# Suffix sums of the prompt attention moved to split float32r operands, and weight loads released and awaited by quarter instead of by half

A Trainium2 kernel in raw Bass, reviewed for correctness before it was run.

## The reference

~~~python
import jax, jax.numpy as jnp
from jax import lax
import numpy as np
D_MODEL = 2048
BATCH = 1
SEQ = 256
DEPTH = 1
DEC_BATCH = 8
DEC_SEQ = 1
PAST_LEN = 256
PAGE_SIZE = 128
N_META = 16
SB_HEADS = 16
SB_HEAD_DIM = 64
D_ATTN = SB_HEADS * SB_HEAD_DIM
SB_SCALE = SB_HEAD_DIM ** -0.5
SB_BIAS_INIT = -7.0
Q_BLOCK = 128
D_CONV = D_MODEL // 2
CONV_WIDTH = 31
PEER_HEADS = 8
PEER_N_KEYS = 128
PEER_N_EXPERTS = PEER_N_KEYS * PEER_N_KEYS
PEER_QUERY_DIM = 256
PEER_HALF = PEER_QUERY_DIM // 2
PEER_TOPK = 16
PEER_TOKEN_CHUNK = 128
IN_COLS = 3 * D_ATTN + 2 * D_CONV + 2 * D_MODEL
SPLITS = (D_ATTN, 2 * D_ATTN, 3 * D_ATTN, 3 * D_ATTN + 2 * D_CONV, 3 * D_ATTN + 2 * D_CONV + D_MODEL)
RMS_EPS = 1e-6
LN_EPS = 1e-5
kernel_name = "hybrid_stickbreak_conformer_peer_step"
def rmsnorm(x, g):
    xf = x.astype(jnp.float32)
    y = xf * lax.rsqrt(jnp.mean(xf * xf, axis=-1, keepdims=True) + RMS_EPS)
    return (y * g.astype(jnp.float32)).astype(x.dtype)
def layernorm(x, g, b):
    xf = x.astype(jnp.float32)
    mu = jnp.mean(xf, axis=-1, keepdims=True)
    var = jnp.mean(jnp.square(xf - mu), axis=-1, keepdims=True)
    y = (xf - mu) * lax.rsqrt(var + LN_EPS)
    return (y * g.astype(jnp.float32) + b.astype(jnp.float32)).astype(x.dtype)
def split_projection(h, w_in):
    bsz, t = h.shape[0], h.shape[1]
    proj = jnp.einsum('btd,dc->btc', h, w_in)
    q, k, v, glu_in, gate_a, gate_c = jnp.split(proj, SPLITS, axis=-1)
    conv_in = glu_in[..., :D_CONV] * jax.nn.sigmoid(glu_in[..., D_CONV:])
    def heads(z):
        return z.reshape(bsz, t, SB_HEADS, SB_HEAD_DIM)
    return heads(q), heads(k), heads(v), conv_in, gate_a, gate_c
def stick_breaking(q, k, v, bias, q_pos, k_pos):
    z = jnp.einsum('bqhd,bshd->bhqs', q, k).astype(jnp.float32) * SB_SCALE
    z = z + bias.astype(jnp.float32)[None, :, None, None]
    visible = (k_pos[None, :] < q_pos[:, None])[None, None]
    log_1m = jnp.where(visible, jax.nn.log_sigmoid(-z), 0.0)
    tail = lax.cumsum(log_1m, axis=3, reverse=True) - log_1m
    a = jnp.where(visible, jnp.exp(jax.nn.log_sigmoid(z) + tail), 0.0)
    o = jnp.einsum('bhqs,bshd->bqhd', a.astype(v.dtype), v)
    return o.reshape(o.shape[0], o.shape[1], D_ATTN)
def sb_prompt(q, k, v, bias):
    bsz, t = q.shape[0], q.shape[1]
    n_blocks = (t - N_META) // Q_BLOCK
    key_pos = jnp.arange(t, dtype=jnp.int32)
    meta_pos = jnp.arange(N_META, dtype=jnp.int32)
    meta_out = stick_breaking(q[:, :N_META], k[:, :N_META], v[:, :N_META], bias, meta_pos, meta_pos)
    def block(b):
        start = N_META + b * Q_BLOCK
        qb = lax.dynamic_slice_in_dim(q, start, Q_BLOCK, axis=1)
        return stick_breaking(qb, k, v, bias, start + jnp.arange(Q_BLOCK, dtype=jnp.int32), key_pos)
    blocks = lax.map(block, jnp.arange(n_blocks, dtype=jnp.int32))
    real = jnp.moveaxis(blocks, 0, 1).reshape(bsz, n_blocks * Q_BLOCK, D_ATTN)
    return jnp.concatenate([meta_out, real], axis=1)
def conv_branch(padded, w_dw, b_dw, ln_g, ln_b):
    y = lax.conv_general_dilated(padded, w_dw[:, None, :], window_strides=(1,), padding='VALID',
                                 dimension_numbers=('NWC', 'WIO', 'NWC'), feature_group_count=D_CONV)
    y = y + b_dw
    return jax.nn.silu(layernorm(y, ln_g, ln_b))
def peer_ffn(h, w_query, sub_keys, expert_u, expert_v):
    shape = h.shape
    flat = h.reshape(-1, shape[-1])
    n = flat.shape[0]
    n_chunks = -(-n // PEER_TOKEN_CHUNK)
    flat = jnp.pad(flat, ((0, n_chunks * PEER_TOKEN_CHUNK - n), (0, 0)))
    def chunk(hc):
        qry = (hc @ w_query).reshape(-1, PEER_HEADS, 2, PEER_HALF)
        s = jnp.einsum('chpk,pnk->chpn', qry, sub_keys).astype(jnp.float32)
        s1, i1 = lax.top_k(s[:, :, 0], PEER_TOPK)
        s2, i2 = lax.top_k(s[:, :, 1], PEER_TOPK)
        cand_s = (s1[..., :, None] + s2[..., None, :]).reshape(-1, PEER_HEADS, PEER_TOPK * PEER_TOPK)
        cand_i = (i1[..., :, None] * PEER_N_KEYS + i2[..., None, :]).reshape(-1, PEER_HEADS, PEER_TOPK * PEER_TOPK)
        top_s, pos = lax.top_k(cand_s, PEER_TOPK)
        idx = jnp.take_along_axis(cand_i, pos, axis=-1)
        gate = jax.nn.softmax(top_s, axis=-1).astype(hc.dtype)
        act = jax.nn.gelu(jnp.einsum('cd,chkd->chk', hc, expert_u[idx]))
        return jnp.einsum('chk,chkd->cd', gate * act, expert_v[idx])
    out = lax.map(chunk, flat.reshape(n_chunks, PEER_TOKEN_CHUNK, shape[-1]))
    return out.reshape(-1, shape[-1])[:n].reshape(shape)
def layer_tail(x, attn, conv_act, gate_a, gate_c, w_pa, w_pc, w_o, g_ffn, w_query, sub_keys, expert_u, expert_v):
    branch_a = jnp.einsum('bta,ad->btd', attn, w_pa)
    branch_c = jnp.einsum('btc,cd->btd', conv_act, w_pc)
    mixed = jax.nn.sigmoid(gate_a) * branch_a + jax.nn.sigmoid(gate_c) * branch_c
    x = x + jnp.einsum('btd,de->bte', mixed, w_o)
    return x + peer_ffn(rmsnorm(x, g_ffn), w_query, sub_keys, expert_u, expert_v)
def setup_inputs(seed: int = 0) -> dict:
    key = jax.random.key(seed)
    ks = jax.random.split(key, 24)
    n_pages = PAST_LEN // PAGE_SIZE
    n_used = DEC_BATCH * n_pages
    n_pool = n_used + (n_used + 3) // 4
    f32 = jnp.float32
    def nrm(k, shape, scale):
        return jax.random.normal(k, shape, f32) * scale
    page_table = jax.random.permutation(ks[0], n_pool)[:n_used].reshape(DEC_BATCH, n_pages).astype(jnp.int32)
    return {
        'x_prompt': nrm(ks[1], (BATCH, SEQ, D_MODEL), 1.0),
        'x_sample': nrm(ks[2], (DEC_BATCH, DEC_SEQ, D_MODEL), 1.0),
        'cache_k': nrm(ks[3], (DEPTH, n_pool, PAGE_SIZE, SB_HEADS, SB_HEAD_DIM), 1.0),
        'cache_v': nrm(ks[4], (DEPTH, n_pool, PAGE_SIZE, SB_HEADS, SB_HEAD_DIM), 1.0),
        'state_conv': nrm(ks[5], (DEPTH, DEC_BATCH, CONV_WIDTH - 1, D_CONV), 0.5),
        'page_table': page_table,
        'meta_tokens': nrm(ks[6], (N_META, D_MODEL), 1.0),
        'norm_mix_g': 1.0 + nrm(ks[7], (DEPTH, D_MODEL), 0.02),
        'w_in': nrm(ks[8], (DEPTH, D_MODEL, IN_COLS), D_MODEL ** -0.5),
        'sb_bias': SB_BIAS_INIT + nrm(ks[22], (DEPTH, SB_HEADS), 0.1),
        'w_dw': nrm(ks[9], (DEPTH, CONV_WIDTH, D_CONV), CONV_WIDTH ** -0.5),
        'b_dw': nrm(ks[10], (DEPTH, D_CONV), 0.02),
        'conv_ln_g': 1.0 + nrm(ks[11], (DEPTH, D_CONV), 0.02),
        'conv_ln_b': nrm(ks[12], (DEPTH, D_CONV), 0.02),
        'w_branch_attn': nrm(ks[13], (DEPTH, D_ATTN, D_MODEL), D_ATTN ** -0.5),
        'w_branch_conv': nrm(ks[14], (DEPTH, D_CONV, D_MODEL), D_CONV ** -0.5),
        'w_out': nrm(ks[15], (DEPTH, D_MODEL, D_MODEL), D_MODEL ** -0.5),
        'norm_ffn_g': 1.0 + nrm(ks[16], (DEPTH, D_MODEL), 0.02),
        'w_query': nrm(ks[17], (DEPTH, D_MODEL, PEER_HEADS * PEER_QUERY_DIM), D_MODEL ** -0.5),
        'sub_keys': nrm(ks[18], (DEPTH, 2, PEER_N_KEYS, PEER_HALF), PEER_HALF ** -0.5),
        'expert_u': nrm(ks[19], (DEPTH, PEER_N_EXPERTS, D_MODEL), D_MODEL ** -0.5),
        'expert_v': nrm(ks[20], (DEPTH, PEER_N_EXPERTS, D_MODEL), 0.5 * PEER_HEADS ** -0.5),
        'norm_final_g': 1.0 + nrm(ks[21], (D_MODEL,), 0.02),
    }
def reference(x_prompt, x_sample, cache_k, cache_v, state_conv, page_table, meta_tokens, norm_mix_g, w_in,
              sb_bias, w_dw, b_dw, conv_ln_g, conv_ln_b, w_branch_attn, w_branch_conv, w_out, norm_ffn_g, w_query,
              sub_keys, expert_u, expert_v, norm_final_g):
    bsz = x_prompt.shape[0]
    dec_b, dec_s = x_sample.shape[0], x_sample.shape[1]
    past_len = page_table.shape[1] * cache_k.shape[2]
    meta = jnp.broadcast_to(meta_tokens[None].astype(x_prompt.dtype), (bsz, N_META, D_MODEL))
    xp = jnp.concatenate([meta, x_prompt], axis=1)
    xs = x_sample
    q_pos_s = past_len + jnp.arange(dec_s, dtype=jnp.int32)
    k_pos_s = jnp.arange(past_len + dec_s, dtype=jnp.int32)
    k_p_list, v_p_list, c_p_list, k_s_list, v_s_list, c_s_list = [], [], [], [], [], []
    for l in range(DEPTH):
        h = rmsnorm(xp, norm_mix_g[l])
        q, k, v, conv_in, gate_a, gate_c = split_projection(h, w_in[l])
        attn = sb_prompt(q, k, v, sb_bias[l])
        padded = jnp.concatenate([jnp.zeros((bsz, CONV_WIDTH - 1, D_CONV), conv_in.dtype), conv_in], axis=1)
        conv_act = conv_branch(padded, w_dw[l], b_dw[l], conv_ln_g[l], conv_ln_b[l])
        xp = layer_tail(xp, attn, conv_act, gate_a, gate_c, w_branch_attn[l], w_branch_conv[l], w_out[l],
                        norm_ffn_g[l], w_query[l], sub_keys[l], expert_u[l], expert_v[l])
        k_p_list.append(k)
        v_p_list.append(v)
        c_p_list.append(padded[:, -(CONV_WIDTH - 1):])
        hs = rmsnorm(xs, norm_mix_g[l])
        q_s, k_s, v_s, conv_in_s, gate_a_s, gate_c_s = split_projection(hs, w_in[l])
        k_past = cache_k[l][page_table].reshape(dec_b, past_len, SB_HEADS, SB_HEAD_DIM)
        v_past = cache_v[l][page_table].reshape(dec_b, past_len, SB_HEADS, SB_HEAD_DIM)
        k_all = jnp.concatenate([k_past, k_s], axis=1)
        v_all = jnp.concatenate([v_past, v_s], axis=1)
        attn_s = stick_breaking(q_s, k_all, v_all, sb_bias[l], q_pos_s, k_pos_s)
        padded_s = jnp.concatenate([state_conv[l].astype(conv_in_s.dtype), conv_in_s], axis=1)
        conv_act_s = conv_branch(padded_s, w_dw[l], b_dw[l], conv_ln_g[l], conv_ln_b[l])
        xs = layer_tail(xs, attn_s, conv_act_s, gate_a_s, gate_c_s, w_branch_attn[l], w_branch_conv[l], w_out[l],
                        norm_ffn_g[l], w_query[l], sub_keys[l], expert_u[l], expert_v[l])
        k_s_list.append(k_s)
        v_s_list.append(v_s)
        c_s_list.append(padded_s[:, -(CONV_WIDTH - 1):])
    y_prompt = rmsnorm(xp, norm_final_g)[:, N_META:]
    y_sample = rmsnorm(xs, norm_final_g)
    k_prompt = jnp.stack(k_p_list)
    v_prompt = jnp.stack(v_p_list)
    conv_prompt = jnp.stack(c_p_list)
    k_sample = jnp.stack(k_s_list)
    v_sample = jnp.stack(v_s_list)
    conv_sample = jnp.stack(c_s_list)
    return (y_prompt, y_sample, k_prompt, v_prompt, conv_prompt, k_sample, v_sample, conv_sample)
_drawn_inputs = setup_inputs
def setup_inputs(seed=0):
    import zlib
    import numpy as np
    out = dict(_drawn_inputs(seed))
    spreads = {}
    factors = {'cache_k': 3.058,
     'cache_v': 2.873,
     'sb_bias': 8.0,
     'b_dw': 3.749,
     'conv_ln_g': 4.952,
     'conv_ln_b': 5.439,
     'w_branch_attn': 2.854,
     'norm_ffn_g': 4.301,
     'norm_final_g': 2.759}
    for name, (base, spread) in spreads.items():
        noise = np.random.default_rng([zlib.crc32(name.encode()), seed]).standard_normal(out[name].shape)
        drawn = base * np.exp(spread * noise) if base else spread * noise
        out[name] = __import__('jax').numpy.asarray(drawn.astype(out[name].dtype))
    for name, factor in factors.items():
        out[name] = (out[name] * factor).astype(out[name].dtype)
    return out
~~~

## The kernel before

This version passed the check below.

Parts that the change does not touch are left out, as marked.

~~~python
from contextlib import ExitStack
import concourse.bass as bass
from concourse import mybir
F32 = mybir.dt.float32
F32R = mybir.dt.float32r
U32 = mybir.dt.uint32
I32 = mybir.dt.int32
ACT = mybir.ActivationFunctionType
ALU = mybir.AluOpType
AX_X = mybir.AxisListType.X
P = 128
D = 2048
KD = D // P
SEQ, DEC, META = 256, 8, 16
LIVE = SEQ + DEC
NT = LIVE + META
HEADS, HD = 16, 64
DA = HEADS * HD
KA = DA // P
DC = 1024
KC = DC // P
TAPS = 31
PAGES = 2
PH, PK = 8, 16
NK = 128
RMS_EPS, LN_EPS = 1e-6, 1e-5
HALF = 8
QT = HALF // 2
RAW, SPLIT = 4, 4
AHEAD = 3
T_IN, T_BR, T_OUT, T_QRY = 72, 16, 16, 16
PAIR_ATT = 24
PAIR_Q, PAIR_V, PAIR_GLU, PAIR_IN = 4, 12, 20, T_IN // 2
PAIR_BR = PAIR_IN + T_BR // 2
PAIR_OUT = PAIR_BR + T_OUT // 2
PAIR_QRY = PAIR_OUT + T_QRY // 2
PAIR_U = PAIR_QRY + NK // 2
HEAD_SPLITS = 28
DEC_PAIRS = 3
SPARE_TILE = 80
GT = 4
TG = 32
TD = LIVE - TG
PARTS = P // TG
TT = 3
NEG_BIG = -3.0e38
MASKED = -1.0e30
# ... lines 48 to 55 left out
def program(nc, ctx, weights, xT, gains, u_tiles, expert_v, v_rows, cache_k, cache_v, stateT, page_table, sb_bias,
# ... lines 57 to 94 left out
    X = 38400
# ... lines 96 to 98 left out
    Y = X + 33792
# ... lines 100 to 107 left out
    Z = at["tmp"]
    h = [place("h_hi", Z, [P, KD, NT], F32R), place("h_lo", Z + 17920, [P, KD, NT], F32R)]
    PADC = TAPS - 1
# ... lines 111 to 120 left out
    ed = place("ed", at["zd"], [P, DEC, PAGES, HEADS])
    sd = place("sd", at["ed"], [P, DEC, PAGES, HEADS])
    assert at["sd"] <= X + 11 * 1056 and at["qb1"] <= X + 16 * 1056
    ring = place("ring", X + 16 * 1056, [P, 4, DA])
    assert at["ring"] <= Y
    GH = 4
    ZW, ZM = GH * 384, 256
    z = place("z", Y, [P, ZW + ZM])
    e = place("e", at["z"], [P, ZW + ZM])
    vn = place("vn", at["e"], [P, 2, 2, P])
    vb = place("vb", at["vn"], [GH * META, 2, P])
    assert at["vb"] <= at["x"]
    sp_ = place("sp_", at["stn"], [P, ZW + ZM])
    kvbd = place("kvbd", at["sp_"], [P, 2 * KA, GH * META])
    selb = place("selb", at["kvbd"], [P, 7 * META])
    tri16 = place("tri16", at["selb"], [GH * META, GH * META])
    m16 = place("m16", at["tri16"], [GH * META, GH])
    bm4 = place("bm4", at["m16"], [GH * META, HEADS // GH, GH])
    bm = place("bm", at["bm4"], [GH * META, HEADS // GH])
    heads8 = place("heads8", at["bm"], [P, 2, 2, 2])
    sel = place("sel", at["heads8"], [P, 2, 2])
    mk16 = place("mk16", at["sel"], [P, HEADS])
    assert at["mk16"] <= 212800
    epad = place("epad", at["stn"], [P, DEC * PAGES, 32])
    vm = [place("vm0", at["epad"], [P, DA]), place("vm1", at["z"], [P, DA])]
    assert at["vm0"] <= at["sp_"] and at["vm1"] <= at["e"]
    QK = at["attn"]
    at_p = [place("at_hi", QK, [P, KA, LIVE], F32R), place("at_lo", QK + 8448, [P, KA, LIVE], F32R)]
    cv_p = [place("cv_hi", QK + 16896, [P, KC, LIVE], F32R), place("cv_lo", QK + 25344, [P, KC, LIVE], F32R)]
    mx = [place("mx_hi", QK + 33792, [P, KD, LIVE], F32R), place("mx_lo", QK + 50688, [P, KD, LIVE], F32R)]
    t2 = place("t2", at["mx_lo"], [P, 2, LIVE])
    W2 = Y + 110592
    work2 = place("work2", W2, [P, 4, LIVE])
    acc2 = place("acc2", at["work2"], [P, LIVE])
    rstd2 = place("rstd2", at["acc2"], [P, LIVE])
    root2 = place("root2", at["rstd2"], [P, LIVE])
    tmp2 = place("tmp2", at["root2"], [P, LIVE])
    raw2 = [place("raw2_hi", QK, [P, KD, LIVE], F32R), place("raw2_lo", QK + 16896, [P, KD, LIVE], F32R)]
    W = place("W", Y, [P, NK, TD])
# ... lines 160 to 176 left out
    RT = 2
# ... lines 178 to 201 left out
    half_sum = place("half_sum", at["x2"], [P, HALF, LIVE])
    assert at["half_sum"] <= at["fin_r"]
    gat = [place(f"gat{b}", at["fin_r"] + 4096 * b, [P, HALF * P]) for b in range(2)]
    assert at["gat1"] <= Y
    ps = ctx.enter_context(nc.psum_tensor("ps", [P, 8, 512], F32))
    u_dram = nc.dram_tensor("u_spill", [NK, P, LIVE], F32, kind="Internal").ap()
    u_rows = u_dram.rearrange("n p (t o) -> (n p t) o", o=1)
    g_dram = nc.dram_tensor("g_spill", [TG, 3, PH * PK], F32, kind="Internal").ap()
    q_dram = nc.dram_tensor("q_spill", [DEC, DA], F32, kind="Internal").ap()
    x2_dram = nc.dram_tensor("x2_spill", [P, KD, LIVE], F32, kind="Internal").ap()
    def sem(name):
        return ctx.enter_context(nc.semaphore(name))
    raw_in = [sem(f"raw_in{s}") for s in range(RAW)]
    hi_done, lo_done, mm_done = sem("hi_done"), sem("lo_done"), sem("mm_done")
    tile_free = [sem("tile_free0"), sem("tile_free1")]
    vec_step = sem("vec_step")
    act_step = sem("act_step")
    steps = {"vec": 0, "act": 0}
    def vchain(ins):
        steps["vec"] += 1
        ins.then_inc(vec_step, 1)
    def vwait(dve):
        dve.wait_ge(vec_step, steps["vec"])
    a_halves = weights
    def load_half(sp, c, s, src):
        sp.wait_ge(hi_done, 2 * c + 2)
        sp.wait_ge(lo_done, 2 * c + 2)
        sp.dma_start(raw[:, s].rearrange("p a b -> p (a b)"), src).then_inc(raw_in[s], 16)
    def raw_quarter(k):
        return raw[:, k // 2 % RAW, QT * (k % 2):QT * (k % 2) + QT]
    def split_hi(act, q0, k):
        act.wait_ge(raw_in[k // 2 % RAW], 2 * q0 + 16 * (k // (2 * RAW)) + 16)
        act.wait_ge(mm_done, q0 + k + 1)
        nc.scalar.copy(hi[k % SPLIT][:], raw_quarter(k)).then_inc(hi_done, 1)
    def split_lo(dve, q0, k):
        dve.wait_ge(hi_done, q0 + k + 2 * RAW + 1)
        dve.wait_ge(mm_done, q0 + k + 1)
        nc.vector.tensor_tensor(lo[k % SPLIT][:], raw_quarter(k), hi[k % SPLIT][:].bitcast(F32),
                                ALU.subtract).then_inc(lo_done, 1)
    def tile_done(eng, i, b):
        eng.wait_ge(mm_done, 8 * i + 4 * b + 4 + SPLIT)
    def quarter_products(pe, q0, k, out, rhs, first, n, start, stop):
        pe.wait_ge(hi_done, q0 + k + 2 * RAW + 1)
        for j in range(QT):
            a = hi[k % SPLIT][:, j]
            pe.matmul(out, a, rhs[0][:, first + j, 0:n], start=start and j == 0, stop=False)
            pe.matmul(out, a, rhs[1][:, first + j, 0:n], start=False, stop=False)
        pe.wait_ge(lo_done, q0 + k + 2 * RAW + 1)
        for j in range(QT):
            m = pe.matmul(out, lo[k % SPLIT][:, j], rhs[0][:, first + j, 0:n], start=False,
                          stop=stop and j == QT - 1)
        m.then_inc(mm_done, 1)
    def pe_tile(pe, i, b, rhs, n, bank=None):
        for r in range(4):
            quarter_products(pe, 8 * i, 4 * b + r, ps[:, b if bank is None else bank, 0:n], rhs, QT * r, n,
                             r == 0, r == 3)
    def pe_pairs(pe, first, last, rhs, n):
        with pe.Fori(first, last) as i:
            for b in range(2):
                pe.wait_ge(tile_free[b], i + 1)
                pe_tile(pe, i, b, rhs, n)
    def four(split, eng, i, b):
        for k in range(4 * b + AHEAD, 4 * b + AHEAD + 4):
            split(eng, 8 * i, k)
    def act_pairs(act, first, last, even, odd):
        with act.Fori(first, last) as i:
            for b, read in ((0, even), (1, odd)):
# ... lines 269 to 274 left out
    CALL = (None, 0, KC, KC + KD)
    CALL_N = KD
# ... lines 277 to 282 left out
    def pe_sum(pe, total, call, tiles, n):
        pe.wait_ge(sq_used, call + tiles)
        pe.matmul(ps[:, 7, 0:n], ones[:], total[:, 0:n], start=True, stop=True).then_inc(sum_ready, 1)
    def act_root(act, rt, nth, dim, e, n, at_bank=7):
        act.wait_ge(sum_ready, nth)
        nc.scalar.activation(rt[:, 0:n], ps[:, at_bank, 0:n], ACT.Sqrt, bias=eps[:, e:e + 1],
                             scale=1.0 / dim).then_inc(root_ready, 1)
    def dve_rstd(dve, n, rt, rs, tp, nth, dim, e, at_bank=7):
# ... lines 291 to 301 left out
        vwait(dve)
    def norm_scaled(src, slots, s, j, g, rs, n):
        nc.vector.scalar_tensor_tensor(out=slots[:, s, 0:n], in0=src[:, j, 0:n],
                                       scalar=gain[:, g, j:j + 1] if isinstance(j, int) else gain[:, g, bass.ds(j, 1)],
                                       in1=rs[:, 0:n], op0=ALU.mult, op1=ALU.mult).then_inc(norm_ready, 1)
    def norm_hi_part(act, parts, slots, s, j, count, n):
        act.wait_ge(norm_ready, count + 1)
        nc.scalar.copy(parts[0][:, j, 0:n], slots[:, s, 0:n]).then_inc(norm_hi, 1)
    def norm_lo_part(dve, parts, slots, s, j, count, n):
        dve.wait_ge(norm_hi, count + 1)
        nc.vector.tensor_tensor(parts[1][:, j, 0:n], slots[:, s, 0:n], parts[0][:, j, 0:n].bitcast(F32),
                                ALU.subtract).then_inc(norm_lo, 1)
    def pe_tile_follow(pe, i, b, rhs, n, ready, count):
        for r in range(4):
            pe.wait_ge(ready, count + QT * (r + 1))
            quarter_products(pe, 8 * i, 4 * b + r, ps[:, b, 0:n], rhs, QT * r, n, r == 0, r == 3)
    x_in = [sem(f"x_in{c}") for c in range(4)]
# ... lines 319 to 322 left out
    rows_ready, part_ready, out_done, kv_done = sem("rows_ready"), sem("part_ready"), sem("out_done"), sem("kv_done")
    conv_done, tap_done = sem("conv_done"), sem("tap_done")
    page_in = [sem(f"page_in{s}") for s in range(4)]
    page_used, zd_done, q_tr, q8_done = sem("page_used"), sem("zd_done"), sem("q_tr"), sem("q8_done")
    q_out_dram, pick_done, epad_zero = sem("q_out_dram"), sem("pick_done"), sem("epad_zero")
    qb_in = [sem("qb_in0"), sem("qb_in1")]
    vm_ready, dec_out = sem("vm_ready"), sem("dec_out")
    d_act, d_vec, d_pe, d_vec2 = sem("d_act"), sem("d_vec"), sem("d_pe"), sem("d_vec2")
    bd_made, bd_ready, at_hi, at_lo = sem("bd_made"), sem("bd_ready"), sem("at_hi"), sem("at_lo")
    vt_ready, vn_ready, z_ready, zm_ready = sem("vt_ready"), sem("vn_ready"), sem("z_ready"), sem("zm_ready")
    last_ready = sem("last_ready")
    z_kept, z_masked, abs_done, e_done = sem("z_kept"), sem("z_masked"), sem("abs_done"), sem("e_done")
    ln_done, sp_ready, t_ready, tm_ready = sem("ln_done"), sem("sp_ready"), sem("t_ready"), sem("tm_ready")
    t_added, a_ready, o_ready, o_done = sem("t_added"), sem("a_ready"), sem("o_ready"), sem("o_done")
    act_go, pe_go, dve_go = sem("act_go"), sem("pe_go"), sem("dve_go")
    NG = HEADS // GH
    NP = DEC * PAGES
    NORM_AT = [1, 2, 3, 4, 5, 6, 8, 9, 10, 12, 13, 14, 16, 17, 19, 20]
    def norm_at(step):
        return NORM_AT.index(step) if step in NORM_AT else None
    GATE_TILES = 2 * (PAIR_IN - PAIR_GLU)
    PAIR_K = PAIR_Q + 1
    PAIR_SOFT = PAIR_K + DEC
    PAIR_PAGES = PAIR_SOFT + 2
    Z_AFTER = [-1, 7, 15, 23]
    T_AFTER = [4, 12, 20, 28]
    O_AFTER = [6, 14, 22, 30]
    TAPS_LEFT = KC * (TAPS - 1)
    def slot(i):
        return 2 * (i % 2) + i // 2
    def main_of(t, i):
        return t[:, 256 * slot(i):256 * slot(i) + 256]
    def last_of(t, i):
        return t[:, 1024 + P * slot(i):1024 + P * slot(i) + P]
    def main_bank(i):
        return ps[:, 2 + i % 2, 256 * (i // 2):256 * (i // 2) + 256]
    def last_bank(i):
        return ps[:, 4, P * slot(i):P * slot(i) + P]
    def taps_of(t):
        return range(TAPS_LEFT * t // GATE_TILES, TAPS_LEFT * (t + 1) // GATE_TILES)
    with nc.Block() as block:
        @block.sync
        def _(sp):
            sp.dma_start(gain[:], gains).then_inc(gain_in, 16)
            for c in range(4):
                sp.dma_start(x[:, QT * c:QT * c + QT], xT[:, QT * c:QT * c + QT]).then_inc(x_in[c], 16)
                sp.dma_start(raw[:, c].rearrange("p a b -> p (a b)"), a_halves[c]).then_inc(raw_in[c], 16)
            for t, src in ((dw, w_dwT), (cvec, conv_vecs), (bias, sb_bias), (pages, page_table)):
                sp.dma_start(t[:], src).then_inc(vec_in, 16)
            sp.dma_start(st[:, 0:KC * DEC * PADC], stateT.rearrange("p j b t -> p (j b t)")).then_inc(vec_in, 16)
            def stream(first, last):
                with sp.Fori(first, last) as i:
                    for s in range(RAW):
                        load_half(sp, 4 * i + s, s, a_halves[4 * i + s])
            stream(1, PAIR_V + 2)
            for b in range(2):
                sp.wait_ge(tile_free[b], PAIR_V + 1)
            sp.dma_start(kvT.rearrange("(j p) t -> p j t", p=P), qkv[:, KA:3 * KA, :]).then_inc(kv_done, 16)
            stream(PAIR_V + 2, PAIR_GLU + 2)
            sp.wait_ge(conv_done, 3 * KC)
# ... lines 383 to 389 left out
        def _(pool):
# ... lines 391 to 395 left out
            nc.gpsimd.memset(ident[:], 0.0).then_inc(const_ready, 1)
            nc.gpsimd.memset(neg_tri[:], -1.0).then_inc(const_ready, 1)
            nc.gpsimd.memset(mask[:], 1.0).then_inc(const_ready, 1)
            nc.gpsimd.memset(neg_ones[:], -1.0).then_inc(const_ready, 1)
            nc.gpsimd.memset(pen[:], 0.0).then_inc(const_ready, 1)
            for j in range(KC):
# ... lines 402 to 411 left out
            nc.gpsimd.iota(iota[:], pattern=[[1, P]], base=0, channel_multiplier=0,
                           allow_small_or_imprecise_dtypes=True).then_inc(const_ready, 1)
            nc.gpsimd.iota(part[:], pattern=[[0, 2]], base=0, channel_multiplier=1,
                           allow_small_or_imprecise_dtypes=True).then_inc(part_ready, 1)
            pool.wait_ge(rows_ready, 1)
            pool.wait_ge(tile_free[0], PAIR_Q + 1)
# ... lines 418 to 427 left out
            pool.wait_ge(const_ready, 10 + KC)
            nc.gpsimd.memset(kvbd[:], 0.0).then_inc(bd_made, 1)
            nc.gpsimd.memset(selb[:], 0.0).then_inc(bd_made, 1)
            nc.gpsimd.memset(m16[:], 1.0).then_inc(bd_made, 1)
            nc.gpsimd.memset(z[:, ZW:ZW + ZM], 0.0).then_inc(bd_ready, 1)
            nc.gpsimd.memset(epad[:], 0.0).then_inc(epad_zero, 1)
            nc.gpsimd.affine_select(out=tri16[:].rearrange("p (a b) -> p a b", a=GH),
# ... lines 435 to 437 left out
            pool.wait_ge(bd_made, 3)
            nc.gpsimd.memset(selb[:, 3 * META:4 * META], -1.0).then_inc(bd_ready, 1)
            nc.gpsimd.affine_select(out=m16[:], in_=m16[:], compare_op=ALU.is_ge, fill=0.0, base=0,
                                    pattern=[[-META, GH]], channel_multiplier=1).then_inc(bd_made, 1)
# ... lines 442 to 471 left out
            nc.gpsimd.tensor_copy(st[:, PADC:PADC + KC * DEC * PADC].rearrange("p (q t) -> p q t", t=PADC)[:, :, 0],
                                  stn[:].rearrange("p j b -> p (j b)")).then_inc(st_new, 1)
        @block.scalar
        def _(act):
# ... lines 476 to 489 left out
            def copy_out(b):
                def f(i):
                    nc.scalar.copy(qkv[:, 2 * i + b, :], ps[:, b, 0:NT]).then_inc(tile_free[b], 1)
                return f
            def glu_gate(i):
                act.wait_ge(glu_done, i - PAIR_V + 1)
                nc.scalar.activation(sg[:], ps[:, 0, 0:NT], ACT.Sigmoid).then_inc(tile_free[0], 1)
            def gate_out(i, b):
                nc.scalar.copy(gates[:, 2 * (i - PAIR_GLU) + b, :], ps[:, b, 0:LIVE]).then_inc(tile_free[b], 1)
            def hi_one(t, r):
                split_hi(act, 8 * (PAIR_GLU + t // 2), 4 * (t % 2) + AHEAD + r)
            def out(t):
                tile_done(act, PAIR_GLU + t // 2, t % 2)
                gate_out(PAIR_GLU + t // 2, t % 2)
            def gate_tile(t):
                for r in range(4):
                    hi_one(t, r)
# ... lines 507 to 569 left out
            for g in range(NG):
# ... lines 571 to 576 left out
                    hi_one(t, r)
                hi_one(t + 1, 0)
                out(t)
                exp_z(g)
                for r in (1, 2, 3):
                    hi_one(t + 1, r)
                hi_one(t + 2, 0)
                out(t + 1)
                ln_z(g)
                for r in (1, 2, 3):
                    hi_one(t + 2, r)
                out(t + 2)
                gate_tile(t + 3)
                gate_tile(t + 4)
                hi_one(t + 5, 0)
                exp_t(g)
                for r in (1, 2, 3):
                    hi_one(t + 5, r)
                out(t + 5)
                if g == NG - 1:
                    act.wait_ge(z_ready, 2 * NG)
                    act.wait_ge(last_ready, 2 * NG)
                    act.wait_ge(zm_ready, NG)
                    act.wait_ge(o_done, 3)
                    act.wait_ge(d_vec, 3)
                    nc.scalar.copy(at_p[0][:, 0:KA // 2], attn[:, 0:KA // 2]).then_inc(at_hi, 1)
                gate_tile(t + 6)
                gate_tile(t + 7)
        @block.tensor
        def _(pe):
# ... lines 607 to 630 left out
            pe_pairs(pe, PAIR_Q + 1, PAIR_V, h, NT)
            def gate_tile(t):
                pe.wait_ge(tile_free[t % 2], PAIR_GLU + t // 2 + 1)
                pe_tile(pe, PAIR_GLU + t // 2, t % 2, h, LIVE)
# ... lines 635 to 653 left out
                for r in range(2):
                    if r:
                        pe.wait_ge(last_ready, 2 * g + 1)
                    for i in (r, 2 + r):
                        q, k = head(g, i)
                        m = pe.matmul(last_bank(i), k[:, P:SEQ], q[:, P:SEQ], start=True, stop=True)
                    m.then_inc(last_ready, 1)
                for j in range(2):
                    m = pe.matmul(ps[0:GH * META, 7, 0:ZM], kvbd[:, 2 * g + j, :], qkv[:, 2 * g + j, 0:SEQ],
                                  start=j == 0, stop=j == 1)
                m.then_inc(zm_ready, 1)
            def suffix_sums(g):
                pe.wait_ge(sp_ready, g + 1)
                for i in range(GH):
                    a, b, o = main_of(sp_, i), last_of(sp_, i), main_bank(i)
                    pe.matmul(o, neg_tri[:], a, start=True, stop=False)
                    pe.matmul(o[:, P:256], neg_ones[:], b, start=False, stop=True)
                    m = pe.matmul(last_bank(i), neg_tri[:], b, start=True, stop=True)
                m.then_inc(t_ready, 1)
                o = ps[0:GH * META, 7, 0:ZM]
                pe.matmul(o, tri16[:], sp_[0:GH * META, ZW:], start=True, stop=False)
                for i in range(GH):
                    mine = selb[:, META * (3 - i):META * (7 - i)]
                    pe.matmul(o, mine, main_of(sp_, i), start=False, stop=False)
                    m = pe.matmul(o[:, P:256], mine, last_of(sp_, i), start=False,
                                  stop=i == GH - 1)
                m.then_inc(tm_ready, 1)
            def outputs(g):
                pe.wait_ge(vn_ready, 2 * (g + 1))
                pe.wait_ge(a_ready, g + 1)
                for j in range(2):
                    pe.matmul(ps[:, 6, 256 * j:256 * j + 256], vb[:, j, :], e[0:GH * META, ZW:], start=True,
                              stop=False, skip_group_check=True)
                    for r in range(2):
                        i = 2 * j + r
                        o = ps[HD * r:HD * r + HD, 6, 256 * j:256 * j + 256]
                        pe.matmul(o, vn[:, 0, j, HD * r:HD * r + HD], main_of(e, i), start=False,
                                  stop=False, skip_group_check=True)
# ... lines 692 to 694 left out
            def suffix_decode():
                pe.wait_ge(d_vec, 2)
                pe.matmul(ps[:, 6, 0:256], neg_tri[:], sd[:], start=True, stop=False)
                pe.matmul(ps[:, 6, 0:256].rearrange("p (b g h) -> p b g h", b=DEC, g=PAGES)[:, :, 0, :], neg_ones[:],
                          sd[:, :, 1, :], start=False, stop=True).then_inc(d_pe, 1)
            def page_outputs(q):
                for s in range(4):
# ... lines 702 to 742 left out
        def _(dve):
# ... lines 744 to 746 left out
            for c in range(4):
                dve.wait_ge(x_in[c], 16)
                for j in range(QT * c, QT * c + QT):
                    dve.wait_ge(raw_h_hi, j + 1)
                    nc.vector.scalar_tensor_tensor(out=h2[1][:, j, :], in0=x[:, j, 0:LIVE], scalar=gain[:, 0, j:j + 1],
                                                   in1=h2[0][:, j, :].bitcast(F32), op0=ALU.mult,
                                                   op1=ALU.subtract).then_inc(raw_h_lo, 1)
                if c < AHEAD:
                    split_lo(dve, 0, c)
# ... lines 756 to 761 left out
            def add_squares(into, more, squares, sums):
# ... lines 763 to 765 left out
                nc.vector.tensor_tensor(sqs[:, into:into + QT, :], sqs[:, into:into + QT, :],
                                        sqs[:, more:more + QT, :], ALU.add).then_inc(x_sum, 1)
            four(split_lo, dve, 0, 0)
            add_squares(0, QT, 2 * QT, 0)
# ... lines 770 to 822 left out
            def page_heads(S):
                dve.wait_ge(page_used, NP + 8 * S + 8)
                nc.vector.tensor_tensor(vm[S][:].rearrange("p (h d) -> p h d", h=HEADS),
                                        ps[:, 2 + 2 * S:4 + 2 * S, :].rearrange("p a (h d) -> p (a h) d", d=HD),
                                        spread(mk16[:], 2, HD), ALU.mult).then_inc(vm_ready, 1)
            def glu_out(c):
                i = PAIR_V + c
# ... lines 830 to 844 left out
            for i in range(PAIR_K, PAIR_GLU):
                b = i - PAIR_K
                for k in range(8):
# ... lines 848 to 852 left out
                    if i == PAIR_SOFT and k == 0:
                        dve.wait_ge(zd_done, NP)
                        vchain(nc.vector.tensor_tensor(zd[:], zd[:], spread(spread(bias[:], 1, PAGES), 1, DEC),
                                                       ALU.add))
                        vwait(dve)
                        nc.vector.tensor_scalar(sd[:], zd[:], 0.0, None, ALU.max).then_inc(d_vec, 1)
                    if i == PAIR_SOFT + 1 and k == 0:
                        dve.wait_ge(d_act, 3)
                        dve.wait_ge(d_vec, 1)
                        nc.vector.tensor_tensor(sd[:], sd[:], ed[:], ALU.add).then_inc(d_vec, 1)
                    if i == PAIR_SOFT + 1 and k == 4:
                        dve.wait_ge(bd_ready, 4)
                        vchain(nc.vector.tensor_tensor(bm4[:], bias[0:GH * META].rearrange("p (g i) -> p g i", i=GH),
                                                       spread(m16[:], 1, NG), ALU.mult))
                        vwait(dve)
                        vchain(nc.vector.tensor_reduce(bm[:], bm4[:], AX_X, ALU.add))
                    if i == PAIR_PAGES and k == 1:
                        dve.wait_ge(d_pe, 1)
                        nc.vector.tensor_tensor(zd[:].rearrange("p b g h -> p (b g h)"), ps[:, 6, 0:256],
                                                zd[:].rearrange("p b g h -> p (b g h)"), ALU.add).then_inc(d_vec2, 1)
                    if i == PAIR_PAGES + 3 and k == 1:
                        page_heads(0)
                    if i == PAIR_PAGES + 4 and k == 3:
                        page_heads(1)
                    if i > PAIR_V and k == 5:
# ... lines 878 to 880 left out
            def tap(j, k):
                return nc.vector.scalar_tensor_tensor(out=yc[:, j, 0:SEQ], in0=cv[:, j, k + META:k + META + SEQ],
                                                      scalar=dw[:, j, k:k + 1], in1=yc[:, j, 0:SEQ],
                                                      op0=ALU.mult, op1=ALU.add)
            def one_tap(o):
                dve.wait_ge(tap_done, o + 1)
                tap(o % KC, 1 + o // KC).then_inc(tap_done, 1)
            def lo_one(t, r):
                split_lo(dve, 8 * (PAIR_GLU + t // 2), 4 * (t % 2) + AHEAD + r)
            def tap_tile(t):
# ... lines 891 to 914 left out
                dve.wait_ge(zm_ready, g + 1)
                nc.vector.tensor_scalar(z[0:GH * META, ZW:], ps[0:GH * META, 7, 0:ZM], bm[:, g:g + 1], None,
                                        ALU.add).then_inc(z_masked, 1)
                nc.vector.tensor_copy(vb[:].rearrange("p j n -> p (j n)"), ps[0:GH * META, 7, ZM:2 * ZM])\
                    .then_inc(vn_ready, 1)
            def mask_z(g):
                for n, c in ((GH, z[:, 0:1024].rearrange("p (i c) -> p i c", i=GH)[:, :, 0:P]),
                             (2 * GH, z[:, 1024:ZW].rearrange("p (i c) -> p i c", i=GH))):
                    dve.wait_ge(z_kept, 2 * GH * g + n)
                    nc.vector.tensor_tensor(c, c, spread(pen[:], 1, GH), ALU.add).then_inc(z_masked, 1)
            def softplus(g):
                dve.wait_ge(ln_done, g + 1)
                nc.vector.scalar_tensor_tensor(out=sp_[:], in0=z[:], scalar=0.0, in1=e[:], op0=ALU.max,
                                               op1=ALU.add).then_inc(sp_ready, 1)
            def add_sums(g):
                zh = z[:, 0:ZW].rearrange("p (i c) -> p i c", i=3)
                dve.wait_ge(t_ready, g + 1)
                nc.vector.tensor_tensor(zh, ps[:, 2:5, :], zh, ALU.add).then_inc(t_added, 1)
                dve.wait_ge(tm_ready, g + 1)
                nc.vector.tensor_tensor(z[0:GH * META, ZW:], ps[0:GH * META, 7, 0:ZM], z[0:GH * META, ZW:],
                                        ALU.add).then_inc(t_added, 1)
            def keep_outputs(g):
                dve.wait_ge(o_ready, g + 1)
                nc.vector.tensor_copy(attn[:, 2 * g:2 * g + 2, 0:SEQ],
                                      ps[:, 6, :].rearrange("p (j t) -> p j t", j=2)).then_inc(o_done, 1)
            first_tap(KC - 1)
            dve.wait_ge(dec_out, 2)
            nc.vector.tensor_copy(attn[:, :, SEQ:LIVE], ps[:, 6, 0:KA * DEC].rearrange("p (j b) -> p j b", j=KA))\
                .then_inc(d_vec, 1)
            for t in range(GATE_TILES):
# ... lines 945 to 970 left out
                        one_tap(o)
                    lo_one(t, 3)
                    for o in taps[len(taps) // 2 + 2:]:
                        one_tap(o)
                elif t - 3 in Z_AFTER:
                    g = Z_AFTER.index(t - 3)
                    for r in range(4):
                        lo_one(t, r)
                        for o in taps[2 * r:2 * r + 2]:
                            one_tap(o)
                        if r == 2:
                            softplus(g)
                else:
                    tap_tile(t)
                if 2 <= t < 6:
                    state_conv(range(2 * (t - 2), 2 * (t - 1)))
                if t == 6:
                    state_newest()
                if t == GATE_TILES - 3:
                    dve.wait_ge(at_hi, 1)
                    nc.vector.tensor_tensor(at_p[1][:, 0:KA // 2], attn[:, 0:KA // 2],
                                            at_p[0][:, 0:KA // 2].bitcast(F32), ALU.subtract).then_inc(at_lo, 1)
    cv_hi, cv_lo = sem("cv_hi"), sem("cv_lo")
    sig_done, x_back = sem("sig_done"), sem("x_back")
    mean_step, mu_ready, cen_done, nrm_done = sem("mean_step"), sem("mu_ready"), sem("cen_done"), sem("nrm_done")
# ... lines 996 to 1000 left out
    PAIR_CV = PAIR_IN + 4
    SIG = 4
    with nc.Block() as block:
        @block.sync
        def _(sp):
            sp.dma_start(x[:], xT).then_inc(x_back, 16)
            def stream(first, last):
                with sp.Fori(first, last) as i:
                    for s in range(RAW):
# ... lines 1010 to 1041 left out
        def _(act):
            js = slice(KA // 2, KA)
            nc.scalar.copy(at_p[0][:, js], attn[:, js]).then_inc(at_hi, 1)
            def sigmoid(q):
                t = slice(SIG * q, SIG * (q + 1))
                nc.scalar.activation(gates[:, t, :], gates[:, t, :], ACT.Sigmoid).then_inc(sig_done, 1)
            sigmoid(0)
            for m in range(32):
# ... lines 1050 to 1067 left out
                if m in (23, 25):
                    js = slice(KC // 2 * ((m - 23) // 2), KC // 2 * ((m - 23) // 2 + 1))
                    act.wait_ge(silu_done, KC)
                    nc.scalar.copy(cv_p[0][:, js], yc[:, js]).then_inc(cv_hi, 1)
            with act.Fori(PAIR_CV, PAIR_BR) as i:
                for b in range(2):
                    four(split_hi, act, i, b)
                    n = 2 * (i - PAIR_CV) + b
                    act.wait_ge(mixed_done, n + 1)
                    nc.scalar.copy(mx[0][:, bass.ds(2 * n, 2), :], gates[:, bass.ds(2 * n, 2), :]).then_inc(mx_hi, 1)
            with act.Fori(PAIR_BR, PAIR_OUT) as i:
                for b in range(2):
# ... lines 1080 to 1102 left out
        def _(pe):
# ... lines 1104 to 1107 left out
            for n in range(8):
                i, b = PAIR_IN + n // 2, n % 2
                pe.wait_ge(tile_free[b], i + 1)
                if n == 0:
# ... lines 1112 to 1115 left out
                    pe.wait_ge(mean_step, KC - 1)
                    pe.matmul(ps[:, 6, 0:LIVE], ones[:], acc2[:], start=True, stop=True).then_inc(mu_ready, 1)
                else:
                    branch_tile(i, b, at_p)
# ... lines 1120 to 1155 left out
        def _(dve):
            js = slice(KA // 2, KA)
            dve.wait_ge(at_hi, 2)
            nc.vector.tensor_tensor(at_p[1][:, js], attn[:, js], at_p[0][:, js].bitcast(F32),
                                    ALU.subtract).then_inc(at_lo, 1)
            for m in range(32):
                n = m // 4
# ... lines 1163 to 1175 left out
                if m in (24, 26):
                    js = slice(KC // 2 * ((m - 24) // 2), KC // 2 * ((m - 24) // 2 + 1))
                    dve.wait_ge(cv_hi, (m - 24) // 2 + 1)
                    nc.vector.tensor_tensor(cv_p[1][:, js], yc[:, js], cv_p[0][:, js].bitcast(F32),
                                            ALU.subtract).then_inc(cv_lo, 1)
                if m % 4 == 3:
                    b = n % 2
# ... lines 1183 to 1205 left out
            with dve.Fori(PAIR_BR, PAIR_OUT) as i:
                for b in range(2):
# ... lines 1208 to 1216 left out
                    nc.vector.scalar_tensor_tensor(out=raw2[1][:, t, :], in0=x[:, t, 0:LIVE],
                                                   scalar=gain[:, 1, bass.ds(t, 1)],
                                                   in1=raw2[0][:, t, :].bitcast(F32), op0=ALU.mult,
                                                   op1=ALU.subtract).then_inc(raw2_lo, 1)
            dve.sem_inc(sc_done, 2)
            def query_out(i, b):
# ... lines 1223 to 1269 left out
    PAIR_H = PAIR_QRY + DEC_PAIRS
    PAIR_R = PAIR_H + PH * HEAD_SPLITS // 8
    PAIR_G = PAIR_R + 2
    DROWS = PH * DEC
    shd_in, rows_zero = sem("shd_in"), sem("rows_zero")
    GROUPS = TD // GT
    GP = GROUPS // 2
    G_AT, ACT_AT, DVE_AT = (1, 5), (2, 6), (3, 7)
    SEL = 16 * (2 + 2 * PH)
    C0 = 4 * PAIR_U
    LATE = NK // 8 - 3
    FIRST = 3
# ... lines 1282 to 1284 left out
    def gather_rows(n):
        index = gidx[:, 1 + n // TG, n % TG:n % TG + 1]
        nc.gpsimd.indirect_dma_start(gat[n % 2][:], None, v_rows,
                                     bass.IndirectOffsetOnAxis(ap=index, axis=0)).then_inc(gat_in[n % 2], 16)
    def halves(eng, w_part, split, between, after_pass):
        def half(p, i, k, last=2):
            c = NK * p + 8 * i + k
            w_part(c + 1, p, i, k + 1)
# ... lines 1293 to 1320 left out
    with nc.Block() as block:
        @block.sync
        def _(sp):
            def u_tiles_in(first, last):
                with sp.Fori(first, last) as i:
                    for s in range(RAW):
# ... lines 1327 to 1346 left out
            for s in range(RAW):
                load_half(sp, C0 + s, s, expert_v[0, s])
                if s == 0:
                    sp.wait_ge(g_ready, GROUPS + 2)
                    for h in range(2):
                        up_in(h, h)
            def stream(first, last):
                with sp.Fori(first, last) as i:
                    for s in range(RAW):
# ... lines 1356 to 1406 left out
        def _(act):
# ... lines 1408 to 1422 left out
            def w_part(c, p, i, k):
                if p == 0 and not (isinstance(i, int) and i == NK // 8 - 1 and k == 8):
                    act.wait_ge(w_mul, 2 * i + k // 4 + 1)
                act.wait_ge(mm_done, 2 * C0 + 2 * c + 2)
                nc.scalar.copy(whl[k % 2][:, 0], W[:, chunk(i, k), :]).then_inc(whi_done, 1)
            for b in range(2):
                four(split_hi, act, PAIR_QRY, b)
# ... lines 1430 to 1491 left out
        def _(dve):
            seen = {"split": 0, "steps": 0}
            def step(ins):
                seen["steps"] += 1
                ins.then_inc(route, 1)
            def lo_next(q0, n=1):
                for _ in range(n):
                    split_lo(dve, q0, AHEAD + seen["split"])
                    seen["split"] += 1
            def top16(rows, tiles, scores, out, q0, base):
                def after():
                    dve.wait_ge(route, base + seen["steps"])
                    dve.sem_inc(route_seen, 1)
                def best8(dst, idx, src):
                    lo_next(q0)
                    step(nc.vector.max(dst, src))
                    lo_next(q0)
                    after()
                    step(nc.vector.max_index(idx.bitcast(U32), dst, src))
                def drop8(dst, src):
                    step(nc.vector.match_replace(src, dst, src, NEG_BIG))
                    after()
# ... lines 1514 to 1567 left out
            DEC_STEPS = seen["steps"]
# ... lines 1569 to 1580 left out
            def soft_first():
                nc.vector.tensor_copy(sums[:, 0], sc[:, :, :, 0]).then_inc(soft, 1)
                dve.wait_ge(soft, 1)
                nc.vector.tensor_tensor(sc, sc, spread(sums[:, 0], 3, PK), ALU.subtract).then_inc(soft, 1)
            def soft_second():
                dve.wait_ge(soft_act, 1)
# ... lines 1587 to 1591 left out
            def transposed():
# ... lines 1593 to 1596 left out
                dve.wait_ge(ch_done, 3)
                nc.vector.tensor_tensor(wT[:, 1], ps[:, 4, 0:TD], wT[:, 0].bitcast(F32), ALU.subtract).then_inc(ch_done, 1)
                dve.wait_ge(ch_done, 4)
            def sel_from_choices():
# ... lines 1601 to 1817 left out
def build(nc, arrays):
    args = {}
    for name, v in arrays.items():
        args[name] = nc.dram_tensor(name, v.shape, mybir.dt.from_np(v.dtype), kind="ExternalInput").ap()
# ... lines 1822 to 1824 left out
    for name, shape in outs.items():
        args[name] = nc.dram_tensor(name, shape, F32, kind="ExternalOutput").ap()
# ... lines 1827 to 1878 left out
~~~

## The change

The prompt's stick-breaking suffix sums ran as plain fp32 matmuls on the softplus tile. The change splits softplus into a rounded float32r part, `sp_hi`, and a float32r remainder, `sp_lo`, and multiplies both by float32r copies of the constant matrices, with wider matmuls that cover a whole PSUM bank. The weight stream is also made finer. Each half tile arrives as two quarter DMAs with a semaphore each, so a quarter can be split as soon as it lands and refilled as soon as it is used.

~~~diff
--- before.py
+++ after.py
@@ -129,22 +129,28 @@
     e = place("e", at["z"], [P, ZW + ZM])
     vn = place("vn", at["e"], [P, 2, 2, P])
     vb = place("vb", at["vn"], [GH * META, 2, P])
     assert at["vb"] <= at["x"]
-    sp_ = place("sp_", at["stn"], [P, ZW + ZM])
-    kvbd = place("kvbd", at["sp_"], [P, 2 * KA, GH * META])
+    sp_hi = place("sp_hi", at["stn"], [P, ZW + ZM], F32R)
+    kvbd = place("kvbd", at["sp_hi"], [P, 2 * KA, GH * META])
     selb = place("selb", at["kvbd"], [P, 7 * META])
     tri16 = place("tri16", at["selb"], [GH * META, GH * META])
     m16 = place("m16", at["tri16"], [GH * META, GH])
     bm4 = place("bm4", at["m16"], [GH * META, HEADS // GH, GH])
     bm = place("bm", at["bm4"], [GH * META, HEADS // GH])
     heads8 = place("heads8", at["bm"], [P, 2, 2, 2])
     sel = place("sel", at["heads8"], [P, 2, 2])
     mk16 = place("mk16", at["sel"], [P, HEADS])
-    assert at["mk16"] <= 212800
+    neg_tri_r = place("neg_tri_r", at["mk16"], [P, P], F32R)
+    neg_ones_r = place("neg_ones_r", at["neg_tri_r"], [P, P], F32R)
+    selb_r = place("selb_r", at["neg_ones_r"], [P, 7 * META], F32R)
+    tri16_r = place("tri16_r", at["selb_r"], [GH * META, GH * META], F32R)
+    assert at["tri16_r"] <= 212800
+    sp_lo = place("sp_lo", at["qkv"], [P, ZW + ZM], F32R)
+    assert at["sp_lo"] <= Z
     epad = place("epad", at["stn"], [P, DEC * PAGES, 32])
     vm = [place("vm0", at["epad"], [P, DA]), place("vm1", at["z"], [P, DA])]
-    assert at["vm0"] <= at["sp_"] and at["vm1"] <= at["e"]
+    assert at["vm0"] <= at["sp_hi"] and at["vm1"] <= at["e"]
     QK = at["attn"]
     at_p = [place("at_hi", QK, [P, KA, LIVE], F32R), place("at_lo", QK + 8448, [P, KA, LIVE], F32R)]
     cv_p = [place("cv_hi", QK + 16896, [P, KC, LIVE], F32R), place("cv_lo", QK + 25344, [P, KC, LIVE], F32R)]
     mx = [place("mx_hi", QK + 33792, [P, KD, LIVE], F32R), place("mx_lo", QK + 50688, [P, KD, LIVE], F32R)]
@@ -210,9 +216,9 @@
     q_dram = nc.dram_tensor("q_spill", [DEC, DA], F32, kind="Internal").ap()
     x2_dram = nc.dram_tensor("x2_spill", [P, KD, LIVE], F32, kind="Internal").ap()
     def sem(name):
         return ctx.enter_context(nc.semaphore(name))
-    raw_in = [sem(f"raw_in{s}") for s in range(RAW)]
+    raw_in = [[sem(f"raw_in{s}_{r}") for r in range(2)] for s in range(RAW)]
     hi_done, lo_done, mm_done = sem("hi_done"), sem("lo_done"), sem("mm_done")
     tile_free = [sem("tile_free0"), sem("tile_free1")]
     vec_step = sem("vec_step")
     act_step = sem("act_step")
@@ -223,15 +229,17 @@
     def vwait(dve):
         dve.wait_ge(vec_step, steps["vec"])
     a_halves = weights
     def load_half(sp, c, s, src):
-        sp.wait_ge(hi_done, 2 * c + 2)
-        sp.wait_ge(lo_done, 2 * c + 2)
-        sp.dma_start(raw[:, s].rearrange("p a b -> p (a b)"), src).then_inc(raw_in[s], 16)
+        for r in range(2):
+            sp.wait_ge(hi_done, 2 * c + r + 1)
+            sp.wait_ge(lo_done, 2 * c + r + 1)
+            sp.dma_start(raw[:, s, QT * r:QT * r + QT].rearrange("p a b -> p (a b)"),
+                         src[:, QT * P * r:QT * P * (r + 1)]).then_inc(raw_in[s][r], 16)
     def raw_quarter(k):
         return raw[:, k // 2 % RAW, QT * (k % 2):QT * (k % 2) + QT]
     def split_hi(act, q0, k):
-        act.wait_ge(raw_in[k // 2 % RAW], 2 * q0 + 16 * (k // (2 * RAW)) + 16)
+        act.wait_ge(raw_in[k // 2 % RAW][k % 2], 2 * q0 + 16 * (k // (2 * RAW)) + 16)
         act.wait_ge(mm_done, q0 + k + 1)
         nc.scalar.copy(hi[k % SPLIT][:], raw_quarter(k)).then_inc(hi_done, 1)
     def split_lo(dve, q0, k):
         dve.wait_ge(hi_done, q0 + k + 2 * RAW + 1)
@@ -331,8 +339,9 @@
     bd_made, bd_ready, at_hi, at_lo = sem("bd_made"), sem("bd_ready"), sem("at_hi"), sem("at_lo")
     vt_ready, vn_ready, z_ready, zm_ready = sem("vt_ready"), sem("vn_ready"), sem("z_ready"), sem("zm_ready")
     last_ready = sem("last_ready")
     z_kept, z_masked, abs_done, e_done = sem("z_kept"), sem("z_masked"), sem("abs_done"), sem("e_done")
+    sp_parts = sem("sp_parts")
     ln_done, sp_ready, t_ready, tm_ready = sem("ln_done"), sem("sp_ready"), sem("t_ready"), sem("tm_ready")
     t_added, a_ready, o_ready, o_done = sem("t_added"), sem("a_ready"), sem("o_ready"), sem("o_done")
     act_go, pe_go, dve_go = sem("act_go"), sem("pe_go"), sem("dve_go")
     NG = HEADS // GH
@@ -365,9 +374,11 @@
         def _(sp):
             sp.dma_start(gain[:], gains).then_inc(gain_in, 16)
             for c in range(4):
                 sp.dma_start(x[:, QT * c:QT * c + QT], xT[:, QT * c:QT * c + QT]).then_inc(x_in[c], 16)
-                sp.dma_start(raw[:, c].rearrange("p a b -> p (a b)"), a_halves[c]).then_inc(raw_in[c], 16)
+                for r in range(2):
+                    sp.dma_start(raw[:, c, QT * r:QT * r + QT].rearrange("p a b -> p (a b)"),
+                                 a_halves[c][:, QT * P * r:QT * P * (r + 1)]).then_inc(raw_in[c][r], 16)
             for t, src in ((dw, w_dwT), (cvec, conv_vecs), (bias, sb_bias), (pages, page_table)):
                 sp.dma_start(t[:], src).then_inc(vec_in, 16)
             sp.dma_start(st[:, 0:KC * DEC * PADC], stateT.rearrange("p j b t -> p (j b t)")).then_inc(vec_in, 16)
             def stream(first, last):
@@ -585,9 +596,15 @@
                 ln_z(g)
                 for r in (1, 2, 3):
                     hi_one(t + 2, r)
                 out(t + 2)
-                gate_tile(t + 3)
+                hi_one(t + 3, 0)
+                hi_one(t + 3, 1)
+                act.wait_ge(sp_ready, g + 1)
+                nc.scalar.copy(sp_hi[:], e[:]).then_inc(sp_parts, 1)
+                hi_one(t + 3, 2)
+                hi_one(t + 3, 3)
+                out(t + 3)
                 gate_tile(t + 4)
                 hi_one(t + 5, 0)
                 exp_t(g)
                 for r in (1, 2, 3):
@@ -662,22 +679,32 @@
                     m = pe.matmul(ps[0:GH * META, 7, 0:ZM], kvbd[:, 2 * g + j, :], qkv[:, 2 * g + j, 0:SEQ],
                                   start=j == 0, stop=j == 1)
                 m.then_inc(zm_ready, 1)
             def suffix_sums(g):
-                pe.wait_ge(sp_ready, g + 1)
-                for i in range(GH):
-                    a, b, o = main_of(sp_, i), last_of(sp_, i), main_bank(i)
-                    pe.matmul(o, neg_tri[:], a, start=True, stop=False)
-                    pe.matmul(o[:, P:256], neg_ones[:], b, start=False, stop=True)
-                    m = pe.matmul(last_bank(i), neg_tri[:], b, start=True, stop=True)
+                parts = sp_hi, sp_lo
+                pe.wait_ge(sp_parts, 2 * (g + 1))
+                for b in range(2):
+                    o = ps[:, 2 + b, :]
+                    last = o.rearrange("p (i c) -> p i c", i=2)[:, :, P:256]
+                    for n in range(2):
+                        pe.matmul(o, neg_tri_r[:], parts[n][:, 512 * b:512 * b + 512], start=n == 0, stop=False)
+                    for n in range(2):
+                        pe.matmul(last, neg_ones_r[:],
+                                  parts[n][:, 1024 + 256 * b:1280 + 256 * b].rearrange("p (i c) -> p i c", i=2),
+                                  start=False, stop=n == 1)
+                for n in range(2):
+                    m = pe.matmul(ps[:, 4, :], neg_tri_r[:], parts[n][:, 1024:ZW], start=n == 0, stop=n == 1)
                 m.then_inc(t_ready, 1)
                 o = ps[0:GH * META, 7, 0:ZM]
-                pe.matmul(o, tri16[:], sp_[0:GH * META, ZW:], start=True, stop=False)
+                for n in range(2):
+                    pe.matmul(o, tri16_r[:], parts[n][0:GH * META, ZW:], start=n == 0, stop=False)
                 for i in range(GH):
-                    mine = selb[:, META * (3 - i):META * (7 - i)]
-                    pe.matmul(o, mine, main_of(sp_, i), start=False, stop=False)
-                    m = pe.matmul(o[:, P:256], mine, last_of(sp_, i), start=False,
-                                  stop=i == GH - 1)
+                    mine = selb_r[:, META * (3 - i):META * (7 - i)]
+                    for n in range(2):
+                        pe.matmul(o, mine, main_of(parts[n], i), start=False, stop=False)
+                    for n in range(2):
+                        m = pe.matmul(o[:, P:256], mine, last_of(parts[n], i), start=False,
+                                      stop=i == GH - 1 and n == 1)
                 m.then_inc(tm_ready, 1)
             def outputs(g):
                 pe.wait_ge(vn_ready, 2 * (g + 1))
                 pe.wait_ge(a_ready, g + 1)
@@ -861,8 +888,12 @@
                         dve.wait_ge(d_vec, 1)
                         nc.vector.tensor_tensor(sd[:], sd[:], ed[:], ALU.add).then_inc(d_vec, 1)
                     if i == PAIR_SOFT + 1 and k == 4:
                         dve.wait_ge(bd_ready, 4)
+                        nc.vector.tensor_copy(neg_tri_r[:], neg_tri[:])
+                        nc.vector.tensor_copy(neg_ones_r[:], neg_ones[:])
+                        nc.vector.tensor_copy(selb_r[:], selb[:])
+                        nc.vector.tensor_copy(tri16_r[:], tri16[:])
                         vchain(nc.vector.tensor_tensor(bm4[:], bias[0:GH * META].rearrange("p (g i) -> p g i", i=GH),
                                                        spread(m16[:], 1, NG), ALU.mult))
                         vwait(dve)
                         vchain(nc.vector.tensor_reduce(bm[:], bm4[:], AX_X, ALU.add))
@@ -923,10 +954,13 @@
                     dve.wait_ge(z_kept, 2 * GH * g + n)
                     nc.vector.tensor_tensor(c, c, spread(pen[:], 1, GH), ALU.add).then_inc(z_masked, 1)
             def softplus(g):
                 dve.wait_ge(ln_done, g + 1)
-                nc.vector.scalar_tensor_tensor(out=sp_[:], in0=z[:], scalar=0.0, in1=e[:], op0=ALU.max,
+                nc.vector.scalar_tensor_tensor(out=e[:], in0=z[:], scalar=0.0, in1=e[:], op0=ALU.max,
                                                op1=ALU.add).then_inc(sp_ready, 1)
+            def softplus_lo(g):
+                dve.wait_ge(sp_parts, 2 * g + 1)
+                nc.vector.tensor_tensor(sp_lo[:], e[:], sp_hi[:].bitcast(F32), ALU.subtract).then_inc(sp_parts, 1)
             def add_sums(g):
                 zh = z[:, 0:ZW].rearrange("p (i c) -> p i c", i=3)
                 dve.wait_ge(t_ready, g + 1)
                 nc.vector.tensor_tensor(zh, ps[:, 2:5, :], zh, ALU.add).then_inc(t_added, 1)
@@ -979,8 +1013,16 @@
                         for o in taps[2 * r:2 * r + 2]:
                             one_tap(o)
                         if r == 2:
                             softplus(g)
+                elif t - 4 in Z_AFTER:
+                    g = Z_AFTER.index(t - 4)
+                    for r in range(4):
+                        lo_one(t, r)
+                        for o in taps[2 * r:2 * r + 2]:
+                            one_tap(o)
+                        if r == 2:
+                            softplus_lo(g)
                 else:
                     tap_tile(t)
                 if 2 <= t < 6:
                     state_conv(range(2 * (t - 2), 2 * (t - 1)))
~~~

## The check

The check is the build for the chip, then a run in the instruction-level simulator with its race detector on. The run must end, and the outputs must be finite and agree with the reference within bounds. The ways it can end:

A. it passes
B. a data race: two accesses to the same memory (SBUF, PSUM or DRAM) that nothing orders, a PSUM bank conflict among them
C. a semaphore race: a wait that different increments can meet, or an increment or clear that is not ordered with a wait and can change what the wait sees
D. deadlock or hang: instructions wait on each other for ever, whether the build finds the cycle, the simulator stops, or the run times out
E. NaN or inf turns up in an output or on the way
F. wrong values: finite, but they differ from the reference by more than the check allows
G. a read of memory that was never written or still holds another tile's data, or an access out of bounds
H. the build refuses the kernel: no space, an operand or instruction that the hardware rules do not allow, or a check of the builder such as low-precision accumulation
I. the chip stops the program with an error

## The review, before the run

**Weight stream.** Quarter r of half c overwrites quarter 2(c−4)+r. `hi_done` and `lo_done` carry an offset of 2·RAW = 8, so release needs 2(c−4)+r+1+8 = 2c+r+1, which is what `load_half` waits for.
- Each `raw_in[s][r]` gets 16 per pair. The wait `2 * q0 + 16 * (k // (2 * RAW)) + 16` with q0 = 8i is 16(i+1), plus 16 when k ≥ 8. This is correct.
- Two DMAs never share a semaphore in flight. The next one on `raw_in[s][r]` is issued only after the ACT split that waited on the previous value.
- The startup loads in `block.sync` are split the same way.

**Column mapping.** `slot(i) = 2*(i%2)+i//2`, so columns 512b to 512b+511 hold the two heads with i%2 = b, in the order of bank 2+b. The `last` view takes columns 128:256 and 384:512, and its operand starts at 1024+256b, slots 2b and 2b+1. Bank 4 takes 1024:1536 in slot order. All match `main_bank` and `last_bank`.

**PSUM groups.** Each bank has one `start`, then accumulation, with `stop` on a column subset in banks 2, 3 and 7. `suffix_decode` already uses that shape with a strided output. N is at most 512, one bank. The start in bank 7 clears only written-bits, as before.

**sp_parts, over four groups.** ACT raises it to 2g+1 and DVE to 2g+2. ACT's next increment waits on `sp_ready` ≥ g+2, which DVE issues after `softplus_lo(g)`. The order is total, so no wait can be met by the wrong increment.

**Deadlock, g = 0.**
- ACT stops in tile 3 after quarter 16, waiting for `softplus(0)`.
- DVE reaches that after lo quarter 13 in tile 2. It needs `ln_done` and hi 13, both earlier in ACT's program.
- Hi 16 needs PE quarter 12, whose lo precedes softplus.
- `softplus_lo(0)` follows lo 17. That needs hi 17, after ACT's copy, and PE quarter 13.
- The sums belong to `T_AFTER` = 4, so no cycle appears. Later groups repeat with period 8.
- The DVE branch fires at t = 3, 11, 19, 27 and keeps the four `lo_one` calls and up to eight taps. An earlier hidden branch catching those t would hang, but the visible schedules give no reason for one.

**Reuse of e, sp_hi, sp_lo.**
- `e` is overwritten in place by softplus. `exp_t(g)` rewrites it only after the chain `sp_parts`, `t_ready`, `t_added`.
- DVE waits for `t_ready` and `tm_ready` before the next softplus, which covers PE's reads of both parts.
- The epad/vm0 bytes under `sp_hi` are free, because DVE passes `dec_out` ≥ 2 before any softplus.

**Constant copies.** DVE reads Pool's constants after `bd_ready` ≥ 4. Pool waited for `const_ready` ≥ 10+KC before the first `bd_ready` increment. The four `tensor_copy` carry no increment, so PE's order comes from the later DVE increment on `sp_parts`. The Trainium skill's PSUM page gives VectorE a strict FIFO queue with updates fired on completion. PE here already relies on the same rule: only the last of several matmuls into banks 2 to 4 raises `t_ready`. No DVE instruction reads these copies.

**Space.** The constants add 512+512+448+256 = 1728 bytes under the 212800 assertion. `sp_lo` needs 7168 bytes between `qkv` and Z. That appears to be the first norm's workspace; if it mirrors `work2` to `tmp2` at NT columns, it is 8 × 1120 = 8960 bytes.

**Least trust.** The placement of `sp_lo` deserves the least trust. If `state_conv`, on DVE at t = 2 to 5, keeps scratch there, it would overwrite a tile PE still reads. The placement lines are hidden.

**Dtypes and numerics.** Every float32r operand is written as float32r. Entries 0 and −1 are exact, and hi plus lo retains softplus to nearly fp32. The K = 64, M = 64 float32r product is a new shape, but its output starts at partition 0 and N is even. All operand bytes are written, since the old softplus already read the whole of `z` and `e`.

Chances: A 79%, B 7%, C 2%, D 3%, E 1%, F 2%, G 1%, H 5%, I 0%.

Forecast: A.

## The result

The version passed the check. It also gave the right result on a Trainium2 chip.

## Why

The pass is direct evidence that the build, the race detector and the values hold. The reasons below come from the printed lines.

**Weight stream.** `split_lo` waits for `q0 + k + 2 * RAW + 1` on `hi_done`, so quarter q brings that count to q + 9. Half c, part r replaces quarter 2(c−4)+r, so release needs 2c + r + 1. `load_half` asks exactly that of both `hi_done` and `lo_done`. `split_hi` picks `raw_in[k // 2 % RAW][k % 2]`, and each such semaphore gains 16 per pair, which matches `2 * q0 + 16 * (k // (2 * RAW)) + 16`. Waiting for one count less of `lo_done` would let a DMA overwrite a quarter still being read. A shared semaphore per half, with the new issue order, would let increments of one quarter satisfy the wait for the other. Both slips were not run.

**The handshake on `sp_parts`.** ACT's copy makes it 2g+1 and `softplus_lo` makes it 2g+2. The next ACT copy waits for `sp_ready` at g+2, which the same DVE queue raises after `softplus_lo(g)`. PE waits for 2(g+1), so both parts are complete.

**No cycle for group 0.** In code order, DVE's `softplus(0)` stands in tile 2 after lo quarter 13, and ACT's wait for it stands in tile 3 after hi quarter 16. Hi 16 needs PE quarter 12, and DVE issues lo 12 before `softplus(0)`. Then `softplus_lo(0)` follows lo 17 in tile 3, which needs hi 17, placed after ACT's copy. By `T_AFTER`, PE comes to the sums after tile 4; that call is among the lines left out. Placing ACT's copy ahead of its quarter splits, or the low part before ACT's copy, would need this count again (not run).

**Reuse.** `softplus` now writes `e` in place. `softplus_lo` reads it before `sp_parts` reaches 2(g+1), and the sums, `t_ready` and `t_added` come later, so a rewrite of `e` held behind `t_added` comes after that read. `add_sums` waits for both `t_ready` and `tm_ready`, so DVE has seen PE finish with `sp_hi` and `sp_lo` before the next group's softplus, if its call stands between them in DVE's order. The calls of `add_sums` are among the lines left out.

**PSUM groups.** `slot` places the two heads with equal i%2 side by side, so 512 columns of a part form one bank. Each bank has one opening product (`start=n == 0`). The `neg_ones_r` products then add into columns 128:256 and 384:512 with `start=False`. A second `start` there would clear the written-bits of the bank, and the product that carries it would replace the partial sums in its own columns instead of adding (not run). The Trainium skill's PSUM page says such an error raises nothing.

**Constants.** The four `tensor_copy` calls carry no increment. They precede the DVE increment of `sp_parts` in one queue, and PE waits on that increment.

**Numerics.** The printed fills of the constants are 0 and −1 (those of `neg_tri` and `tri16` are partly left out), and two products per constant sufficed here. Dropping `sp_lo` would leave only the rounded part (not run; how far off is not known).

**Not settled.** The evidence does not show who else uses the bytes of `sp_lo` and of the new constants, only that no unordered or wrong use was found. Nor does it measure the accuracy of the float32r sums, or say whether the change is faster.

## On a chip

The chip run also gave the right result, but one right run cannot show every timing: the constant copies carry no increment of their own, so PE sees them through a later increment of the same queue. That rests on the code and on the Trainium skill's PSUM page, which gives VectorE a strict FIFO queue and ties an attached increment to completion.

## The review in hindsight

The forecast was right. The step that decided it was the count for group 0: ACT waits after hi quarter 16 for a softplus that stands after lo quarter 13, and of PE hi 16 needs no quarter past 12. The release count 2c + r + 1 and the `sp_parts` order closed two other ways to fail.

There are two small gaps. The change adds five semaphores, four in `raw_in` and `sp_parts`, and the review never set them against the 256 on the core, of which some are reserved. For the bytes of the new constants, the review checked only space ("under the 212800 assertion") and not whether other data lives in those bytes before or after. The guess of 8960 bytes for the region of `sp_lo` was marked as a guess. `assert at["sp_lo"] <= Z` settles the end of the tile at build time.

## What to carry to other kernels

When a load is cut into smaller pieces, recompute both the release count and the arrival count per piece, and give each piece in flight that is waited for on its own a semaphore of its own. When one tile becomes two parts made on two engines, write down the order of their increments and trace one group against the code order of every engine. When several matmuls are merged into one accumulation group in a bank, check that just one of them, the first issued, opens the group and that later ones meant to add cover only columns already written since that `start`.
